# A change to a kernel

A Trainium2 kernel in raw Bass. Each change is traced through the code before it is run; then its result is given, and at the end why.

## The inputs

From the reference program:

~~~python
D_MODEL = 1024
BATCH = 1
SEQ = 256
DEPTH = 2
GRID_W = 64
CTX_LEN = 256
EPS = 1e-6
ROPE_BASE = 10000.0
ATTN_BLOCK = 128
A_HEADS = 4
A_DK = 128
A_DV = 128
A_WIDTH = A_HEADS * A_DK
HGRN_CHUNK = 16
B_HEADS = 4
B_HALF = 64
B_DV = 2 * B_HALF
B_WIDTH = B_HEADS * B_DV
EVEN_IN = 5 * A_WIDTH + 3 * B_WIDTH
C_HEADS = 16
C_KV_HEADS = 4
C_HEAD_DIM = 64
C_WINDOW = 128
ODD_IN = (C_HEADS + 2 * C_KV_HEADS) * C_HEAD_DIM
N_EXPERTS = 16
N_GROUPS = 4
EXPERTS_PER_GROUP = N_EXPERTS // N_GROUPS
TOP_K = 2
D_EXPERT = 1024
MOE_BLOCK = 128
N_EVEN = (DEPTH + 1) // 2
N_ODD = DEPTH // 2
F32 = jnp.float32
DEPTH_2 = 1
F_GROUP_W = 128
F_WIDTH = D_MODEL // 2
F_GROUPS = F_WIDTH // F_GROUP_W
D_INNER = (3 * D_MODEL) // 2
SSD_HEAD_DIM = 64
SSD_HEADS = D_INNER // SSD_HEAD_DIM
SSD_GROUPS = 4
D_STATE = 128
CONV_W = 3
CHUNK = 128
CONV_CH = D_INNER + 2 * SSD_GROUPS * D_STATE
N_BRANCH = 2
P_IN = F_WIDTH + D_INNER + CONV_CH + 2 * SSD_HEADS + N_BRANCH * D_MODEL
EC_FACTOR = 2
def setup_inputs(seed=0):
    out = dict(first_inputs(seed))
    for name, value in second_inputs(seed + 1).items():
        if name != "x":
            out[name + "_2"] = value
    return out
def setup_inputs(seed=0):
    import zlib
    import numpy as np
    out = dict(_drawn_inputs(seed))
    spreads = {}
    factors = {'hgrn_lb_logits': 3.872,
     'hgrn_onorm_g': 3.215,
     'swa_sink': 8.0,
     'norm_ffn_post_2': 4.029,
     'd_skip_2': 2.953}
    for name, (base, spread) in spreads.items():
        noise = np.random.default_rng([zlib.crc32(name.encode()), seed]).standard_normal(out[name].shape)
        drawn = base * np.exp(spread * noise) if base else spread * noise
        out[name] = __import__('jax').numpy.asarray(drawn.astype(out[name].dtype))
    for name, factor in factors.items():
        out[name] = (out[name] * factor).astype(out[name].dtype)
    return out
~~~

## The kernel

This version passes the check below. Parts that the changes do not touch are left out, as marked.

~~~python
import math
import numpy as np
import concourse.bass as bass
from concourse import mybir
P = 128
D = 1024
NS = 5
SLOT = 8 * 512
F32 = mybir.dt.float32
U32 = mybir.dt.uint32
I32 = mybir.dt.int32
F32R = mybir.dt.float32r
# ... lines 13 to 76 left out
        self.sem, self.base, self.step = sem, base, step
    def __call__(self, n):
        return self.sem, self.base + self.step * (n + 1)
class Signals:
    def __init__(self, nc):
        self.nc, self.idle, self.made = nc, {}, 0
    def new(self, name, by, step=1):
        idle = self.idle.setdefault(by, [])
        if idle:
            sem, base = idle.pop(0)
        else:
            self.made += 1
            sem, base = self.nc.alloc_semaphore(f"{name}_{self.made}"), 0
        sig = Sig(sem, base, step)
        sig.by = by
        return sig
# ... lines 93 to 97 left out
        self.eng, self.sem, self.n = eng, sem, 0
# ... lines 99 to 104 left out
    def settle(self, ins):
        self.add(ins)
        self.eng.wait_ge(self.sem, self.n)
class Pieces:
    def __init__(self):
        self.rows, self.at = [], {}
        self.slot, self.use, self.prev, self.order, self.count = [], [], [], [], {"pe": 0, "dve": 0}
    def add(self, key, src, by, k=8, width=512):
        self.at[key] = len(self.rows)
# ... lines 114 to 116 left out
    def place(self, slots, start, end, extra=(), once=(), first=0, going=None):
# ... lines 118 to 135 left out
def program(nc, I, out):
    pe, dve, act, pool, sp = nc.tensor, nc.vector, nc.scalar, nc.gpsimd, nc.sync
    S = Signals(nc)
    vs = Steps(dve, nc.alloc_semaphore("vector_step"))
    gs = Steps(pool, nc.alloc_semaphore("gpsimd_step"))
    met = {e: Steps(e, nc.alloc_semaphore(f"{n}_met")) for e, n in ((pe, "tensor"), (dve, "vector"), (act, "scalar"))}
# ... lines 142 to 152 left out
    def tile(name, words, at, dt=F32, parts=P):
# ... lines 154 to 162 left out
    X = fixed("X", 4 * D).rearrange("p (c d) -> p c d", c=4)
# ... lines 164 to 178 left out
    def bank(i, n=1):
        return PS[:, i * 512:(i + n) * 512]
    def room(name, words, at, dt=F32, parts=P):
# ... lines 182 to 199 left out
    def mm(o, l, r, start, stop, **kw):
        return pe.matmul(o, l, r, start=start, stop=stop, **kw)
    W = Pieces()
# ... lines 203 to 256 left out
    moe2 = len(W.rows)
# ... lines 258 to 264 left out
    end2 = len(W.rows)
    W.place(range(NS), 0, end0)
    W.place(range(NS), end0, end1, extra=(5, 6, 7, 10), first=moe1 + NS)
    W.place(range(3), end1, moe2)
    W.place((), moe2, end2, extra=(3, 4, 8, 11, 9), once=(9,), first=moe2 + 3, going=moe2 - 3)
# ... lines 270 to 275 left out
    def piece(key):
        n = W.at[key]
        s, (_, _, k, width) = W.slot[n], W.rows[n]
        a = ring_t[:, s * SLOT:(s + 1) * SLOT] if s < NS else wide_slots[s]
        return chunked(a[:, 0:k * width], k), n
# ... lines 281 to 285 left out
    def landed(n):
        return landed_sems[W.slot[n]], 16 * (W.use[n] + 1)
    def consumed(n):
        return used(W.order[n])
# ... lines 290 to 307 left out
    def sync_pieces(start, end):
        for n in range(start, end):
            src, by, k, width = W.rows[n]
            before = W.prev[n]
            if before is not None and W.rows[before][1] == "pe":
                sp.wait_ge(*consumed(before))
            elif before is not None:
                sp.wait_ge(*cut_low(last_unit[before]))
            dst, _ = piece(next_key[n])
            sp.dma_start(dst, src).then_inc(landed(n)[0], 16)
    next_key = {n: key for key, n in W.at.items()}
    class Cut:
# ... lines 320 to 337 left out
        def vector(self, i):
            if i >= self.n:
                return
            w, _ = self.weights(i)
# ... lines 342 to 344 left out
        def tensor_T(self, i, outs, parts, q):
# ... lines 346 to 348 left out
            for j, o in enumerate(outs):
                sl = slice(j * P, (j + 1) * P)
# ... lines 351 to 356 left out
        def tensor(self, i, outs, parts, q, first, last):
            h, l = (two(a) for a in self.bufs[i % len(self.bufs)])
            pe.wait_ge(*self.low(self.first + i))
            for o, (th, tl) in zip(outs, parts):
                for c in range(2):
# ... lines 362 to 364 left out
                    end = mm(o, tl(2 * q + c), h[:, c, :], False, e_)
            end.then_inc(self.done.sem, 1)
        def tensor_row(self, i, outs, parts, k):
# ... lines 368 to 373 left out
            for j, o in enumerate(outs):
                end = mm(o, xl, h[:, j, :], False, k == 7)
            end.then_inc(self.done.sem, 1)
# ... lines 377 to 380 left out
    def normed(chunks, shift, scale, U, HT, rs, squares, there=(), mod_there=()):
# ... lines 382 to 390 left out
        def of_bank(t):
            r = groups[t // 4]
            for j in range(2):
                k = 2 * (t % 4) + j
                yield (HT[:, k, 256 * r:256 * r + 256], bank(t)[:, 256 * j:256 * j + 256],
                       MT[:, k, scale + r:scale + r + 1], MT[:, k, shift + r:shift + r + 1])
        class stage:
            def scalar():
                if squares is not None:
                    for s in there:
                        act.wait_ge(*s)
                    for i, c in enumerate(chunks):
                        if i:
                            act.wait_ge(*squared(i - 1))
                        act.activation(squares, X[:, c, :], ACT.Square, accum_out=rs[:, i:i + 1]).then_inc(squared.sem, 1)
                act.wait_ge(*meant(0))
                act.activation(rs[:, 0:n], rs[:, 0:n], ACT.Sqrt).then_inc(rooted.sem, 1)
                act.wait_ge(*inverted(0))
                for i in range(1, n, 2):
                    act.mul(U[:, chunks[i], :], X[:, chunks[i], :], rs[:, i:i + 1]).then_inc(odd_made.sem, 1)
                act.wait_ge(*mod_kept(0))
                for t in range(1, nb, 2):
                    act.wait_ge(*turned(t))
                    for dst, src, by, plus in of_bank(t):
                        ins = act.activation(dst, src, ACT.Identity, bias=plus, scale=by)
                    ins.then_inc(odd.sem, 1)
            def vector_mean():
                if squares is not None:
# ... lines 419 to 422 left out
                dve.tensor_scalar(rs[:, 0:n], rs[:, 0:n], 1.0 / D, EPS, ALU.mult, ALU.add).then_inc(meant.sem, 1)
# ... lines 424 to 426 left out
            def vector_rows():
                dve.wait_ge(*rooted(0))
                dve.reciprocal(rs[:, 0:n], rs[:, 0:n]).then_inc(inverted.sem, 1)
                dve.wait_ge(*inverted(0))
                for i in range(0, n, 2):
                    dve.tensor_scalar(U[:, chunks[i], :], X[:, chunks[i], :], rs[:, i:i + 1], None, ALU.mult).then_inc(even_made.sem, 1)
            def vector_out():
                dve.wait_ge(*mod_kept(0))
                for t in range(0, nb, 2):
                    dve.wait_ge(*turned(t))
                    for dst, src, by, plus in of_bank(t):
                        ins = dve.tensor_scalar(dst, src, by, plus, ALU.mult, ALU.add)
# ... lines 439 to 468 left out
        S.retire(n if squares is not None else 0, squared)
# ... lines 470 to 482 left out
    h4 = lambda a: a.rearrange("p (h t) -> p h t", h=4)
    allc = (0, 1, 2, 3)
    mod_place = [room("mod_place", 1536, at) for at in (9984, 14336, 12032, 12032, 12032, 12032, 19456, 19456)]
    MODS = []
    for tag, half, bias, gains, dst, js in (
# ... lines 488 to 492 left out
        for h in range(2):
            MODS.append((tag, half, bias, gains, dst, js, h))
# ... lines 495 to 507 left out
    def mod_gpsimd(u):
        _, _, bias, gains, _, _, h = MODS[u]
        _, GB, br = mod_tiles(u)
        sl = slice(512 * h, 512 * h + 512)
# ... lines 512 to 522 left out
    def mod_tensor(u):
        tag, half, _, _, _, js, h = MODS[u]
        sums, _, br = mod_tiles(u)
        groups, whole = mod_banks(u)
        for j in js:
            w, n = piece((tag, j, h))
            pe.wait_ge(*landed(n))
            if j == js[0] and u:
                pe.wait_ge(*(mod_taken if u < 6 else mod_done)(u - 1))
            for c in range(8):
                q = c % 4
                last = mm(groups[32 * q:32 * q + 32, :], CP[:, half, c, 10 - 2 * j:42 - 2 * j], w[:, c, :],
                          j == js[0] and c < 4, j == js[-1] and c > 3, skip_group_check=True)
            last.then_inc(used.sem, 1)
            yield
# ... lines 538 to 546 left out
        yield
    def mod_vector(u):
        tag, _, _, _, dst, js, h = MODS[u]
        sums, GB, _ = mod_tiles(u)
        for _ in js:
            yield
        dve.wait_ge(*consumed(W.at[tag, js[-1], h]))
        dve.tensor_copy(sums, mod_banks(u)[0]).then_inc(mod_taken.sem, 1)
        o = MOD[:, 512 * h:512 * h + 512] if dst is None else GB
# ... lines 556 to 558 left out
        yield
    def mod_scalar(u):
        _, _, _, _, dst, js, h = MODS[u]
        _, GB, _ = mod_tiles(u)
        for _ in js:
            yield
        act.wait_ge(*mod_done(u))
        act.dma_start(dst[:, 512 * h:512 * h + 512], GB).then_inc(mod_out.sem, 16)
        yield
    def all_of(g):
        for _ in g:
            pass
    def in_turns(*parts):
        parts = list(parts)
        while parts:
            for g in list(parts):
                for _ in g:
                    break
                else:
                    parts.remove(g)
    c_in, consts_in, x_in = (S.new(n, "sp_q", 16) for n in ("c_in", "consts_in", "x_in"))
# ... lines 580 to 582 left out
    def front_sync():
        for n, name in enumerate(("c", "c_ctx", "c_2", "c_ctx_2")):
            v = I[name] if name in ("c_ctx", "c_ctx_2") else I[name][0]
            sp.dma_start(c_rows[8 * n:8 * n + 8, :], v.rearrange("(a b) -> a b", b=P)).then_inc(c_in.sem, 16)
        sp.dma_start(KC, I["consts"][:, 0:C_KEEP]).then_inc(consts_in.sem, 16)
        sp.dma_start(X[:, 0:2, :], I["x"][0].rearrange("(c p) d -> p c d", p=P)).then_inc(x_in.sem, 16)
        sp.dma_start(X[:, 2:4, :], I["ctx"][0].rearrange("(c p) d -> p c d", p=P)).then_inc(x_in.sem, 16)
        sync_pieces(0, end0)
    def front_tensor():
# ... lines 592 to 596 left out
        for u in range(2):
            all_of(mod_tensor(u))
# ... lines 599 to 604 left out
    def front_vector():
# ... lines 606 to 610 left out
        for half in range(2):
            for r in range(2):
                dve.tensor_copy(CP[:, half, :, 10 + r], CT[:, 16 * half + 8 * r:16 * half + 8 * r + 8]).then_inc(c_set.sem, 1)
        normed0.vector_mean()
        normed0.vector_rows()
        for u in range(2):
            all_of(mod_vector(u))
# ... lines 618 to 636 left out
    Q, FF, FB = (fm(room(n, 2048, 2048 * i)) for i, n in enumerate(("Q", "FF", "FB")))
    V = chunked(room("V", 2048, 6144), 4)
    lv = room("levels", 352, 8192)
    small_top[0] = 8
    lbr, on, lg, lb, oml, t8 = small(128), small(128), small(24), small(8), small(8), small(8)
# ... lines 642 to 661 left out
    def part_scalar(HT, HP, q):
        sl = slice(2 * q, 2 * q + 2)
        act.copy(HP[0][:, sl, :], HT[:, sl, :]).then_inc(part_high.sem, 1)
    def part_vector(HT, HP, q):
        sl = slice(2 * q, 2 * q + 2)
        dve.wait_ge(*part_high(q))
        dve.tensor_tensor(HP[1][:, sl, :], HT[:, sl, :], HP[0][:, sl, :].bitcast(F32), ALU.subtract).then_inc(part_low.sem, 1)
    def project_a_scalar():
# ... lines 670 to 677 left out
        for n in range(3):
# ... lines 679 to 683 left out
            for h in range(4):
                dst = (Q, FF, FB)[n][:, :, h, :]
                ins = act.activation(dst, chunked(bank(4 * (n % 2) + h), 4), ACT.Silu if n == 0 else ACT.Sigmoid)
# ... lines 687 to 694 left out
    def project_a_vector():
# ... lines 696 to 744 left out
        for c in allc:
            dve.tensor_copy(V[:, c, :], bank(4 + c)).then_inc(v_taken.sem, 1)
# ... lines 747 to 780 left out
    for d in range(2):
        recur.append({n: S.new(f"{n}_{d}", by) for by, names in (
            ("dve", ("diff", "weighed", "gathered", "grown", "o_taken", "left", "keyed", "s_taken")),
            ("act", ("end_exp", "exped", "grow_exp", "left_exp", "t_taken", "placed", "assembled")),
            ("pe", ("scored", "o_made", "t_made", "s_made"))) for n in names})
    def chunk_order(d):
        return ((2, 3, 0, 1), (3, 2, 1, 0))[d]
    def hgrn_bank(d, k):
        return bank(3 * d + k % 3)
    def halves(d):
        return (1, 0) if d == 0 else (0, 1)
    def level_bank(d, step, l):
        return hgrn_bank(d, 10 * step + max(l - 1, 0))
    def level_view(a, l):
        return a.rearrange("p (n s b) -> p n s b", s=2, b=64 >> l)
    def level_tiles(d, step, l):
        e2, _, ee, kk, qq, _, _, _ = hgrn_tiles[d]
# ... lines 798 to 800 left out
    def hgrn_vector(d):
        _, lt, _, _, _, A_, tA, Sf = hgrn_tiles[d]
        near_ = near_blocks[d]
        S_, et, R = h4(Sf), ets[d], recur[d]
        end = 127 if d == 0 else 0
        qs, ks = halves(d)
        def take_output(step):
            c = chunk_order(d)[step]
            b = hgrn_bank(d, 10 * step + 8)
# ... lines 810 to 816 left out
        def take_state(step):
            b = hgrn_bank(d, 10 * step + 9)
            dve.wait_ge(*R["s_made"](step))
            if step == 0:
                ins = dve.tensor_copy(Sf, b)
            else:
                dve.wait_ge(*R["end_exp"](step))
                for h in range(4):
                    ins = dve.scalar_tensor_tensor(out=S_[:, h, :], in0=S_[:, h, :], scalar=et[:, h:h + 1],
                                                   in1=h4(b)[:, h, :], op0=ALU.mult, op1=ALU.add)
            ins.then_inc(R["s_taken"].sem, 1)
        for step, c in enumerate(chunk_order(d)):
            Qf = Q[:, c, :, :].rearrange("p h t -> p (h t)")
            kt_, cum = keys_and_sums(d, c)
            yield
            for i in range(10):
# ... lines 833 to 836 left out
                if i < 7:
# ... lines 838 to 845 left out
                    e, _ = level_tiles(d, step, l)
# ... lines 847 to 862 left out
                if 4 <= i:
# ... lines 864 to 868 left out
                    if l == 2:
# ... lines 870 to 872 left out
                        ins = dve.tensor_tensor(h4(near_), h4(b), mask4, ALU.mult)
                    else:
                        dve.wait_ge(*R["gathered"](6 * step + l - 3))
                        ins = dve.copy_predicated(h4(near_), mask4.bitcast(U32), h4(b))
                    ins.then_inc(R["gathered"].sem, 1)
                if i == 7 and step < 3:
                    dve.tensor_tensor(h4(lt), h4(cum)[:, :, end:end + 1].to_broadcast([P, 4, P]), h4(cum),
                                      ALU.subtract).then_inc(R["left"].sem, 1)
                yield
# ... lines 882 to 886 left out
            yield
            yield
            yield
        take_output(3)
    def hgrn_scalar(d):
        _, lt, _, _, _, A_, tA, Sf = hgrn_tiles[d]
        et, R = ets[d], recur[d]
        end = 127 if d == 0 else 0
        qs, ks = halves(d)
        def place_far(step):
            b = h4(level_bank(d, step, 0))
# ... lines 898 to 902 left out
            for at, n in ((0, 64), (0, 32), (64, 32)):
                s_, t_ = slice(at + n * ks, at + n * ks + n), slice(at + n * qs, at + n * qs + n)
                ins = act.copy(h4(A_)[s_, :, t_], b[s_, :, t_])
            ins.then_inc(R["placed"].sem, 1)
        for step, c in enumerate(chunk_order(d)):
            _, cum = keys_and_sums(d, c)
            yield
            for i in range(10):
# ... lines 911 to 918 left out
                if i == 6 and step < 3:
                    if step:
                        act.wait_ge(*R["s_taken"](step - 1))
                    act.activation(et, h4(cum)[:, :, end], ACT.Exp).then_inc(R["end_exp"].sem, 1)
# ... lines 923 to 925 left out
                if i == 8 and step < 3:
                    act.wait_ge(*R["left"](step))
                    act.activation(lt, lt, ACT.Exp).then_inc(R["left_exp"].sem, 1)
                yield
            act.wait_ge(*R["gathered"](6 * step + 5))
            for i in range(4):
                sl = slice(32 * i, 32 * i + 32)
                ins = act.copy(h4(A_)[sl, :, sl], h4(near_blocks[d])[sl, :, :])
            ins.then_inc(R["assembled"].sem, 1)
            yield
            if step == 3:
                return
            yield
            act.wait_ge(*R["t_made"](step))
            act.copy(tA, hgrn_bank(d, 10 * step + 7)).then_inc(R["t_taken"].sem, 1)
            yield
    def hgrn_tensor(d):
# ... lines 943 to 954 stand in the diff
            yield
            for i in range(10):
                if 1 <= i < 9:
                    l = i - 1
                    if l > 4:
                        pe.wait_ge(*R["gathered"](6 * step + l - 5))
                    elif l == 4:
                        pe.wait_ge(*R["placed"](step))
                    elif step and l != 1:
                        pe.wait_ge(*R[("t_taken", "", "o_taken", "s_taken")[l]](step - 1))
# ... lines 965 to 970 left out
                    if l < 2:
                        n = 64 >> l
                        for at in range(0, P, 2 * n):
                            s_, t_ = slice(at + n * ks, at + n * ks + n), slice(at + n * qs, at + n * qs + n)
                            for h in range(4):
                                last = mm(h4(b)[s_, h, t_], h4(kl)[:, h, s_], h4(ql)[:, h, t_], True, True)
                    else:
                        for h in range(4):
                            for j in range(4):
# ... lines 980 to 987 stand in the diff
                pe.wait_ge(*R["gathered"](6 * step + 3))
                pe.wait_ge(*R["keyed"](step))
                for h in range(4):
                    last = pe.transpose(b[:, h, :], h4(lt)[:, h, :], ident)
                last.then_inc(R["t_made"].sem, 1)
                yield
            b = h4(hgrn_bank(d, 10 * step + 8))
            pe.wait_ge(*R["assembled"](step))
            if step:
                pe.wait_ge(*R["grown"](step - 1))
            for h in range(4):
                last = mm(b[:, h, :], h4(A_)[:, h, :], V[:, c, h * P:(h + 1) * P], True, step == 0)
                if step:
                    last = mm(b[:, h, :], h4(level_tiles(d, step, 6)[1])[:, h, :], S_[:, h, :], False, True)
            last.then_inc(R["o_made"].sem, 1)
# ... lines 1003 to 1022 stand in the diff
            pool.memset(hgrn_tiles[d][5], 0.0).then_inc(cleared.sem, 1)
# ... lines 1024 to 1032 stand in the diff
        R = recur[d]
        S.retire(4, R["o_taken"], R["o_made"])
        S.retire(28, R["diff"], R["weighed"], R["exped"])
        S.retire(24, R["gathered"])
        S.retire(32, R["scored"])
        S.retire(4, R["placed"], R["assembled"])
        S.retire(3, R["end_exp"], R["grown"], R["left"], R["keyed"], R["s_taken"], R["grow_exp"], R["left_exp"], R["t_taken"],
                 R["t_made"], R["s_made"])
# ... lines 1041 to 1055 left out
    def onorm_vector():
# ... lines 1057 to 1060 left out
        for c in allc:
            vs.add(dve.tensor_reduce(ss[:, 4 * c:4 * c + 4], h4(squares[c]), AX.X, ALU.add))
# ... lines 1063 to 1067 left out
        for c in allc:
            for h in range(4):
                sl = slice(h * P, (h + 1) * P)
# ... lines 1071 to 1085 left out
    hm = h4
# ... lines 1087 to 1100 left out
    NZ = XROWS // P
    def project_b_gpsimd():
# ... lines 1103 to 1107 left out
        for dst, n in [(XP, n) for n in range(NZ)] + [(YP, n) for n in range(16, NZ)]:
            pool.dma_start(dst[n * P:(n + 1) * P, :].rearrange("p (a b) -> p a b", a=4),
# ... lines 1110 to 1130 left out
    def project_b_vector():
        def rope(dst, i, b):
            dve.wait_ge(*rope_made(i))
            vs.add(dve.tensor_tensor(rope_t, b[:, 0:256], KC[:, C_SIN:C_SIN + 256], ALU.mult))
            vs.settle(dve.tensor_tensor(dst, dst, KC[:, C_COS:C_COS + 256], ALU.mult))
            dve.tensor_tensor(dst, dst, rope_t, ALU.add).then_inc(roped.sem, 1)
# ... lines 1137 to 1171 left out
    def part_vector2(q):
        sl = slice(2 * q, 2 * q + 2)
# ... lines 1174 to 1210 left out
    sts = [small(8) for _ in range(4)]
# ... lines 1212 to 1219 left out
    def staggered_turns(n, *stages):
        for i in range(n + len(stages) - 1):
# ... lines 1222 to 1224 left out
            yield
    def staggered(n, *stages):
        all_of(staggered_turns(n, *stages))
    def diff_tensor():
        def scores(u):
# ... lines 1230 to 1233 left out
            for m in range(2):
                pr = slice(64 * m, 64 * m + 64)
# ... lines 1236 to 1257 left out
    def diff_scalar():
        def exps(u):
            nk, st = keys_of(u // 4)[1], sts[u % 4]
            act.wait_ge(*maxed(u))
            for m in range(2):
                ins = act.activation(Pm[m][u % 4][:, 0:nk], bank(2 * (u % 2) + m)[:, 0:nk], ACT.Exp,
                                     bias=st[:, m:m + 1], scale=0.125, accum_out=st[:, 2 + m:3 + m])
# ... lines 1265 to 1276 left out
    def diff_vector():
# ... lines 1278 to 1299 left out
        def keep(u):
            if u % 4 == 3:
                dve.wait_ge(*valued(u))
                first = inv[:, 2 * u - 6:2 * u + 2].rearrange("p (h m) -> p h m", m=2)[:, :, 0:1]
                dve.tensor_tensor(h4(YB[:, u // 4, :]), h4(bank(6 + u // 4 % 2)), first.to_broadcast([P, 4, P]),
# ... lines 1305 to 1311 left out
        for c in allc:
            vs.add(dve.tensor_reduce(ss[:, 4 * c:4 * c + 4], h4(Pm[0][c]), AX.X, ALU.add))
# ... lines 1314 to 1318 left out
        for c in allc:
            for h in range(4):
                sl = slice(h * P, (h + 1) * P)
# ... lines 1322 to 1358 left out
    def wo_scalar():
# ... lines 1360 to 1365 left out
        for c in allc:
# ... lines 1367 to 1369 left out
            act.activation(SQ, X[:, c, :], ACT.Square, accum_out=XS[:, c:c + 1]).then_inc(x_squared.sem, 1)
    def wo_vector():
        for t in range(8):
            c, j = t // 2, 4 * (t % 2)
            sl = slice(c * P, (c + 1) * P)
# ... lines 1375 to 1382 left out
        for h in range(2):
            for q in range(4):
                cutW.vector(4 * h + q + 2)
            sl = slice(h * 512, h * 512 + 512)
# ... lines 1387 to 1407 left out
    def routed(layer, chunks, BL, zeroed, resume):
# ... lines 1409 to 1421 left out
        aff, sel, o1, o2, t1, t2, pos, blk, tt = (small(N) for _ in range(9))
# ... lines 1423 to 1425 left out
        cnt, inc, exc, ew, oe = (small(16) for _ in range(5))
# ... lines 1427 to 1479 left out
        def route_scalar():
            def rows(ts):
# ... lines 1482 to 1488 left out
            rows(range(2 * nch))
        def first_of_max(dst, val, weights, view, k):
            vs.settle(dve.tensor_reduce(red, view(val), AX.X, ALU.max))
            vs.settle(dve.tensor_tensor(view(dst), view(val), red.unsqueeze(2).to_broadcast([P, nch, k]), ALU.is_equal))
            vs.settle(dve.tensor_tensor(view(dst), view(dst), weights.unsqueeze(1).to_broadcast([P, nch, k]), ALU.mult))
            vs.settle(dve.tensor_reduce(red, view(dst), AX.X, ALU.max))
            vs.settle(dve.tensor_tensor(view(dst), view(dst), red.unsqueeze(2).to_broadcast([P, nch, k]), ALU.is_equal))
# ... lines 1496 to 1571 left out
        if wide:
# ... lines 1573 to 1576 left out
            hid = [room("hid", D, 16384 + D * i) for i in range(2)]
            yo = [room("yo", D, 18432 + D * i) for i in range(2)]
        else:
# ... lines 1580 to 1582 left out
            hid = [room("hid", 512, 4096 + 512 * i) for i in range(2)]
            yo = [room("yo", 512, 5120), tile("yo", 512, CP0)]
        order = (("g", 0), ("g", 1), ("u", 0), ("u", 1), ("d", 0), ("d", 1))
        class Blocks:
            def __init__(self, more):
                tag = f"more_{layer}_" if more else ""
# ... lines 1589 to 1592 left out
                self.xe_in = [new(f"xe_in_{i}", "sp_q" if more else "pool_q", 16) for i in range(2)]
# ... lines 1594 to 1599 left out
                if more:
                    self.piece_in = [new(f"piece_in_{i}", "sp_q", 16) for i in range(NS)]
# ... lines 1602 to 1608 left out
            def __getitem__(self, at):
                m, mt, h = at
                if not self.more:
                    w, n = piece((layer, m, mt, h))
                    return w, landed(n), consumed(n) if not wide else None
# ... lines 1614 to 1616 left out
            def unit(self, i):
                m, j = divmod(i, 24)
                w, there, _ = self[m, "gud"[j // 8], j // 4 % 2]
# ... lines 1620 to 1636 left out
        def wide_turn_scalar(B, t, dst, j):
            act.wait_ge(*B.turned(t))
            act.copy(dst[0][:, j:j + 4, :], chunked(bank(6 + t % 2), 4)).then_inc(B.high.sem, 1)
# ... lines 1640 to 1680 left out
        def wide_silu(B, m):
            act.wait_ge(*B.cut.through(B.first_unit(m, "g") + 7))
            for h in range(2):
                act.activation(hid[m % 2][:, h * 512:h * 512 + 512], bank(h), ACT.Silu).then_inc(B.silu.sem, 1)
        def wide_hidden(B, m):
            dve.wait_ge(*B.cut.through(B.first_unit(m, "u") + 7))
            for h in range(2):
                sl = slice(h * 512, h * 512 + 512)
                dve.wait_ge(*B.silu(2 * m + h))
                dve.tensor_tensor(hid[m % 2][:, sl], hid[m % 2][:, sl], bank(2 + h), ALU.mult).then_inc(B.hidden.sem, 1)
# ... lines 1691 to 1800 left out
        def narrow_pair(B, m, mt, T, b):
            for part in range(2):
                w, there, _ = B[m, mt, part]
# ... lines 1804 to 1830 left out
        def narrow_scalar(B, m):
            i = m % 2
            act.wait_ge(*B[m, "g", 1][2])
            act.activation(hid[i], bank(i), ACT.Silu).then_inc(B.silu.sem, 1)
# ... lines 1835 to 1841 left out
        def narrow_vector(B, m):
# ... lines 1843 to 1845 left out
            dve.tensor_tensor(hid[i], hid[i], bank(2 + i), ALU.mult).then_inc(B.hidden.sem, 1)
# ... lines 1847 to 1895 left out
        def more_sync(m):
            expert = nc.sync.value_load(OE[0:1, m:m + 1], min_val=0, max_val=15)
            if m > 1:
                sp.wait_ge(*(B2.turned(B2.turn_of(m - 2, "x") + 1) if wide else B2.x_turned(m - 2)))
            sp.dma_start(xe[m % 2][0:BL, :], XP[(m + 16) * BL:(m + 17) * BL, :]).then_inc(B2.xe_in[m % 2].sem, 16)
            for k, (mt, h) in enumerate(order):
                if k >= NS:
                    sp.wait_ge(*B2.let_go(m, k - NS))
                elif m:
                    sp.wait_ge(*B2.let_go(m - 1, k if k else NS))
# ... lines 1906 to 1952 left out
        R = [room("row", D, D * i) for i in range(2 * nch)]
# ... lines 1954 to 1979 left out
        def combine_scalar():
# ... lines 1981 to 1984 left out
            for i, c in enumerate(chunks):
# ... lines 1986 to 1988 left out
                act.activation(SQ, X[:, c, :], ACT.Square, accum_out=XS[:, c:c + 1]).then_inc(x_squared.sem, 1)
# ... lines 1990 to 2001 left out
        sp.wait_ge(*row_in[0 if layer else nch - 1](1))
# ... lines 2003 to 2009 left out
    mod_there, _, _ = routed(0, allc, P, xp_zero(2 * NZ - 17), (end0, moe1 + NS))
# ... lines 2011 to 2040 left out
    def qkv_tensor():
# ... lines 2042 to 2054 left out
        for u in range(14):
            w, n = piece(("qkv", u // 4 if u < 8 else 2))
            if u in (0, 4, 8):
                pe.wait_ge(*landed(n))
# ... lines 2059 to 2118 left out
    def window_tensor():
        def scores(p):
            qi, h, g, us = pair_of(p)
# ... lines 2122 to 2126 left out
        def turn(p):
            qi, h, g, us = pair_of(p)
# ... lines 2129 to 2135 left out
        def values(p):
            qi, h, g, us = pair_of(p)
# ... lines 2138 to 2148 left out
    def window_scalar():
        def exps(p):
            qi, h, g, us = pair_of(p)
# ... lines 2152 to 2158 left out
        def take(p):
            qi, h, g, us = pair_of(p)
# ... lines 2161 to 2166 left out
        def keep(p):
            qi, h, g, us = pair_of(p)
# ... lines 2169 to 2172 left out
    def window_vector():
        def biases(p):
            qi, h, g, us = pair_of(p)
# ... lines 2176 to 2185 left out
        def shares(p):
            qi, h, g, us = pair_of(p)
            st = sts[p % 4]
            dve.wait_ge(*exped(us[1]))
# ... lines 2190 to 2193 left out
        def take(p):
            qi, h, g, us = pair_of(p)
            if p % 2:
                dve.wait_ge(*turned(us[1]))
# ... lines 2198 to 2217 left out
    xc = (0, 1)
# ... lines 2219 to 2223 left out
    def owo_tensor():
# ... lines 2225 to 2227 left out
        for h in range(2):
            w, n = piece(("owo", h))
            pe.wait_ge(*landed(n))
# ... lines 2231 to 2234 left out
    def owo_scalar():
        ready_table(ACT.Sqrt)
        for c in xc:
# ... lines 2238 to 2240 left out
            act.activation(SQ, X[:, c, :], ACT.Square, accum_out=XS[:, c:c + 1]).then_inc(x_squared.sem, 1)
    def owo_vector():
# ... lines 2243 to 2245 left out
        for h in range(2):
            sl = slice(h * 512, h * 512 + 512)
            for c in xc:
                k = 2 * h + c
                dve.wait_ge(*(consumed(W.at["owo", h]) if c else projected(h)))
# ... lines 2251 to 2272 left out
    def wide_ring_sync():
# ... lines 2274 to 2276 left out
        sp.wait_ge(*mod_out(5))
# ... lines 2278 to 2290 left out
    def last_norm_scalar():
# ... lines 2292 to 2294 left out
        for i, c in enumerate((2, 3, 0, 1)):
# ... lines 2296 to 2299 left out
            act.activation(SQ, X[:, c, :], ACT.Square, accum_out=rs2[:, c:c + 1]).then_inc(x2_squared.sem, 1)
# ... lines 2301 to 2343 left out
    def conv_tensor():
        def convolve(i):
# ... lines 2346 to 2348 left out
            if i < 4:
                w, n = piece(("xbc", 4))
                if i == 0:
                    pe.wait_ge(*landed(n))
# ... lines 2353 to 2386 left out
        pe.wait_ge(*landed(n))
# ... lines 2388 to 2431 left out
    def conv_vector():
        def mix(i):
# ... lines 2434 to 2436 left out
            rows = [(a[:, 0:256].rearrange("p (r t) -> p r t", r=4), b[:, 0:256].rearrange("p (r t) -> p r t", r=4), 64)]
            if T == 512:
                rows.append((a[:, 256:512].rearrange("p (r t) -> p r t", r=1), b[:, 256:512].rearrange("p (r t) -> p r t", r=1), 256))
            dve.wait_ge(*conv_scaled(i))
            for av, bv, L in rows:
# ... lines 2442 to 2444 left out
            for av, bv, L in rows:
# ... lines 2446 to 2469 left out
        dve.wait_ge(*consumed(W.at["dt", 0]))
# ... lines 2471 to 2499 left out
    STATES = (("to", 0, 2, True), ("to", 1, 3, True), ("to", 0, 3, False), ("to", 1, 2, False), ("from", 0, 0, True),
# ... lines 2501 to 2521 left out
    def states_scalar():
        act.copy(unit_mask, ident)
        act.copy(far_mask, KC[:, C_NF:C_NF + 2 * P])
        for k, (_, d, c, _) in enumerate(STATES[0:2]):
# ... lines 2526 to 2529 left out
        for n in (4, 5):
            _, d, c, _ = STATES[into[n]]
# ... lines 2532 to 2536 left out
    def states_vector():
        def weigh(n):
            _, d, c, _ = STATES[into[n]]
# ... lines 2540 to 2615 left out
    def within_scalar(c):
        for u in range(12):
# ... lines 2618 to 2621 left out
            for hh in range(2):
                for d in range(2):
                    col = c * 48 + d * 24 + 2 * u + hh
                    sl = slice((hh * 2 + d) * P, (hh * 2 + d + 1) * P)
                    ins = act.activation(decay[v % 3][:, sl], bank(v % 3)[:, sl], ACT.Exp, bias=NA[:, col:col + 1])
            ins.then_inc(decay_exped.sem, 1)
    def within_vector(c):
        def weigh(u):
# ... lines 2630 to 2634 left out
            both = dd.rearrange("p (h d t) -> p h d t", h=2, d=2)
            vs.settle(dve.tensor_tensor(two(ww), both[:, :, 0, :], both[:, :, 1, :], ALU.add))
# ... lines 2637 to 2653 left out
    cut_mix = [[room("cut", 1024, at + 1024 * i, F32R) for i in range(2)] for at in (0, 2048, 19968)]
# ... lines 2655 to 2683 left out
    rs = small(8)
# ... lines 2685 to 2715 left out
    def four_there(h, c):
        return consumed(W.at["four", h]) if c else four_made(h)
# ... lines 2718 to 2722 left out
    def mix_tensor():
# ... lines 2724 to 2783 left out
        for h in range(2):
            w, n = piece(("four", h))
            pe.wait_ge(*landed(n))
# ... lines 2787 to 2813 left out
    def mix_scalar():
# ... lines 2815 to 2834 left out
        for c in xc:
# ... lines 2836 to 2838 left out
            act.activation(junk, Y2[:, c, :], ACT.Square, accum_out=rs[:, c:c + 1]).then_inc(y_squared.sem, 1)
        act.wait_ge(*y_scaled(0))
        act.activation(rs[:, 0:2], rs[:, 0:2], ACT.Sqrt).then_inc(y_rooted.sem, 1)
# ... lines 2842 to 2880 left out
        for c in xc:
# ... lines 2882 to 2884 left out
            act.activation(junk_out, SB[:, c, :], ACT.Square, accum_out=rs[:, c:c + 1]).then_inc(out_squared.sem, 1)
        act.wait_ge(*out_scaled(0))
        act.activation(rs[:, 0:2], rs[:, 0:2], ACT.Sqrt).then_inc(out_rooted.sem, 1)
        for c in xc:
# ... lines 2889 to 2891 left out
            act.activation(SQ, X[:, c, :], ACT.Square, accum_out=XS[:, c:c + 1]).then_inc(x_squared.sem, 1)
    def mix_vector():
# ... lines 2894 to 2904 left out
        def norm_y(c):
            dve.scalar_tensor_tensor(out=Y2[:, c, :], in0=Y2[:, c, :], scalar=rs[:, c:c + 1], in1=sn,
# ... lines 2907 to 2915 left out
        dve.tensor_scalar(rs[:, 0:2], rs[:, 0:2], 1.0 / 1536, EPS, ALU.mult, ALU.add).then_inc(y_scaled.sem, 1)
        dve.wait_ge(*y_rooted(0))
        vs.settle(dve.reciprocal(rs[:, 0:2], rs[:, 0:2]))
# ... lines 2919 to 2947 left out
        for j, n in enumerate(GATES):
# ... lines 2949 to 2951 left out
            sl = slice(n % 2 * 512, n % 2 * 512 + 512)
# ... lines 2953 to 2969 left out
        dve.tensor_scalar(rs[:, 0:2], rs[:, 0:2], 1.0 / D, EPS, ALU.mult, ALU.add).then_inc(out_scaled.sem, 1)
        dve.wait_ge(*out_rooted(0))
        vs.settle(dve.reciprocal(rs[:, 0:2], rs[:, 0:2]))
        dve.wait_ge(*gate_spread(0))
        for c in xc:
            vs.settle(dve.scalar_tensor_tensor(out=SB[:, c, :], in0=SB[:, c, :], scalar=rs[:, c:c + 1], in1=bank(0, 2),
# ... lines 2976 to 2989 left out
    rs, rw = small(8), small(256)
# ... lines 2991 to 2996 left out
    HH, HL = chunked(room("H_high", 2 * D, 13312, F32R), 2), [room("H_low", D, at, F32R) for at in (16640, 4096)]
# ... lines 2998 to 3002 left out
    hid = [X[:, 2 + i, :] for i in range(2)]
# ... lines 3004 to 3009 left out
        "logits", "affinity_turned", "places_turned", "xe_made", "sw_turned"))
    shifted, af_made, placed_, picked, sw_made = (S.new(n, "dve") for n in (
        "shifted", "affinities", "places", "picked", "sw_made"))
    ROW_BANKS, XE_BANKS = (1, 2, 3, 7), (0, 4, 5, 6, 1, 2, 3, 7)
    af_exped = S.new("affinity_exped", "act")
    even_taken, odd_taken = S.new("even_taken", "dve"), S.new("odd_taken", "act")
# ... lines 3016 to 3021 stand in the diff
        pool.wait_ge(*rw_set(0))
        pool.dma_start(chunked(rw, 8)[:, :, 0:16], I["w_router_2"][0].rearrange("(c p) e -> p c e", p=P)).then_inc(rw_in.sem, 16)
# ... lines 3024 to 3030 stand in the diff
            pe.wait_ge(*s)
        for k in range(8):
            q = k % 4
            last = mm(bank(0)[32 * q:32 * q + 32, 0:256], chunked(rw, 8)[:, k, :], HT2[:, k, :], k < 4, k > 3, skip_group_check=True)
        last.then_inc(parts_made.sem, 1)
        for t in range(4):
# ... lines 3037 to 3088 left out
    def choice_vector():
# ... lines 3090 to 3119 left out
        for t in range(4):
            c, g = divmod(t, 2)
            sl = slice(512 * g, 512 * g + 512)
# ... lines 3123 to 3150 left out
    ye_taken, summed = S.new("ye_taken", "act"), S.new("tokens_summed", "pe")
    gate_spread, gate_taken = S.new("gate_spread", "pe"), S.new("gate_taken", "dve")
    f_squared, f_scaled, f_rooted = S.new("f_squared", "act"), S.new("f_scaled", "dve"), S.new("f_rooted", "act")
    finished, out_stored = S.new("finished", "dve"), S.new("out_stored", "act_q", 16)
    def experts_tensor():
        def pair(b, T, g, j, mt):
            for part in range(2):
                both = [piece((2, 4 * g + k, mt, part)) for k in (j, j + 1)]
                for _, n in both:
# ... lines 3160 to 3165 stand in the diff
                            last = mm(bank(b + h)[32 * k:32 * k + 32, :], T[:, c, first:first + 32],
                                      w[:, i, 512 * h:512 * h + 512], c == 0, c == 7)
                            if i == 3 and h:
                                last.then_inc(used.sem, 1)
        for h in range(2):
            last = mm(bank(h), ident[0:12, 10:11].to_broadcast([12, P]), MOD[:, h * 512:h * 512 + 512], True, True)
        last.then_inc(gate_spread.sem, 1)
        for g in range(4):
# ... lines 3174 to 3182 left out
            for h in range(2):
                pe.wait_ge(*hidden(2 * g + h))
                for k in range(4):
                    last = pe.transpose(bank(6 + h)[:, k * P:(k + 1) * P], hid[i][:, h * 512 + k * P:h * 512 + (k + 1) * P], ident)
                last.then_inc(h_turned.sem, 1)
            pe.wait_ge(*h_taken(2 * g + 1))
            for j in (0, 2):
                pair(4, hidT[i], g, j, "d")
            if g == 0:
                pe.wait_ge(*gate_taken(0))
            for h in range(2):
# ... lines 3194 to 3200 stand in the diff
                act.wait_ge(*consumed(W.at[2, 4 * g + 3, "g", 1]))
                act.activation(hid[g % 2][:, h * 512:h * 512 + 512], bank(4 + h), ACT.Silu).then_inc(silu_.sem, 1)
            for h in range(2):
# ... lines 3204 to 3214 stand in the diff
            act.wait_ge(*finished(c))
            act.dma_start(out[0, c * P:(c + 1) * P, :], X[:, c, :]).then_inc(out_stored.sem, 16)
        act.wait_ge(*out_stored(1))
    def experts_vector():
        dve.wait_ge(*gate_spread(0))
        dve.tensor_copy(gate_row, bank(0, 2)).then_inc(gate_taken.sem, 1)
        for g in range(4):
            i = g % 2
            for h in range(2):
                t, sl = 2 * g + h, slice(h * 512, h * 512 + 512)
                dve.wait_ge(*consumed(W.at[2, 4 * g + 3, "u", 1]))
                dve.wait_ge(*silu_(t))
                dve.tensor_tensor(hid[i][:, sl], hid[i][:, sl], bank(6 + h), ALU.mult).then_inc(hidden.sem, 1)
# ... lines 3228 to 3234 stand in the diff
        dve.wait_ge(*gate_taken(0))
        for c in xc:
            vs.settle(dve.scalar_tensor_tensor(out=F2[:, c, :], in0=bank(2 * c, 2), scalar=rs[:, c:c + 1], in1=gate_row,
                                               op0=ALU.mult, op1=ALU.mult))
            dve.tensor_tensor(X[:, c, :], X[:, c, :], F2[:, c, :], ALU.add).then_inc(finished.sem, 1)
    experts_tensor()
# ... lines 3241 to 3261 left out
~~~

## The check

Each version is built for the chip and then run in the instruction-level simulator with its race detector on. The run must end, and the outputs must be finite and agree with the reference within bounds. A version can fail by a data race, a semaphore race, a deadlock, NaN or inf, wrong values, a read of memory that it has not written, or a refusal by the build. The simulator fills memory that was never written with NaN and refuses most reads of bytes that still belong to an earlier tile. The race detector takes semaphore waits and drains, with what follows from them, as order. Queue order serves between TensorE's matmuls and transposes, except in the row-tile case below; on another engine it does not order a compute instruction's write after an earlier compute instruction's read, whatever the distance. It also counts as data races, when nothing orders them, two engines on one PSUM bank and 32-partition quadrant, reads included; two matmuls from different row tiles of one tiling mode into one bank and quadrant; and two Pool instructions in which different Q7 cores both read or both write the same 16 partitions, the cores being counted from each operand's start partition. A wait on an engine's compute instruction covers its earlier compute instructions. Most reads of SBUF or PSUM bytes last written under another tensor's name are refused, padding included.

## Change 1, to the kernel above

~~~diff
--- before.py
+++ after.py
@@ -943,12 +943,6 @@
         _, lt, _, _, _, A_, tA, Sf = hgrn_tiles[d]
         S_, R = h4(Sf), recur[d]
         qs, ks = halves(d)
-        def make_state(step):
-            b = h4(hgrn_bank(d, 10 * step + 9))
-            pe.wait_ge(*R["t_taken"](step))
-            for h in range(4):
-                last = mm(b[:, h, :], h4(tA)[:, h, :], V[:, chunk_order(d)[step], h * P:(h + 1) * P], True, True)
-            last.then_inc(R["s_made"].sem, 1)
         for step, c in enumerate(chunk_order(d)):
             Qf = Q[:, c, :, :].rearrange("p h t -> p (h t)")
             kt_, _ = keys_and_sums(d, c)
@@ -980,8 +974,6 @@
                                 sl = slice(32 * j, 32 * j + 32)
                                 last = mm(b[sl, 32 * h:32 * h + 32], h4(kl)[:, h, sl], h4(ql)[:, h, sl], True, True)
                     last.then_inc(R["scored"].sem, 1)
-                if step and i == 1:
-                    make_state(step - 1)
                 yield
             if step < 3:
                 b = h4(hgrn_bank(d, 10 * step + 7))
@@ -1003,20 +995,17 @@
             yield
             if step == 3:
                 return
+            b = h4(hgrn_bank(d, 10 * step + 9))
+            pe.wait_ge(*R["t_taken"](step))
+            for h in range(4):
+                last = mm(b[:, h, :], h4(tA)[:, h, :], V[:, c, h * P:(h + 1) * P], True, True)
+            last.then_inc(R["s_made"].sem, 1)
             yield
-    def mods(one, us, at=None):
-        t = 0
+    def mods(one, us, turns=1):
         for u in us:
-            work = one(u)
-            left = True
-            while left:
-                if at is None or t % 14 in at:
-                    left = next(work, "end") != "end"
-                    if not left:
-                        break
-                t += 1
-                yield
-    BESIDE_LEVELS = (2, 3, 4, 5, 6, 7)
+            for _ in one(u):
+                for _ in range(turns):
+                    yield
     def hgrn_gpsimd():
         after_meeting(pool, 1)
         for d in range(2):
@@ -1024,9 +1013,9 @@
         for u in range(2, 6):
             mod_gpsimd(u)
     hgrn_gpsimd()
-    in_turns(hgrn_tensor(0), hgrn_tensor(1), mods(mod_tensor, range(2, 6), at=BESIDE_LEVELS))
-    in_turns(hgrn_vector(0), hgrn_vector(1), mods(mod_vector, range(2, 6), at=BESIDE_LEVELS))
-    in_turns(hgrn_scalar(0), hgrn_scalar(1), mods(mod_scalar, range(2, 6), at=BESIDE_LEVELS))
+    in_turns(hgrn_tensor(0), hgrn_tensor(1), mods(mod_tensor, range(2, 6), turns=2))
+    in_turns(hgrn_vector(0), hgrn_vector(1), mods(mod_vector, range(2, 6), turns=2))
+    in_turns(hgrn_scalar(0), hgrn_scalar(1), mods(mod_scalar, range(2, 6), turns=2))
     for eng in (pe, act, dve):
         meet(eng)
     for d in range(2):
@@ -3016,6 +3005,7 @@
     a3 = two(af)
     after_mix = met[pe].n
     norm3 = normed(xc, 6, 8, H, HT2, XS, None)
+    last_halves = S.new("last_halves", "sp_q", 16)
     def choice_gpsimd():
         after_meeting(pool, after_mix)
         pool.memset(rw, 0.0).then_inc(rw_set.sem, 1)
@@ -3024,7 +3014,14 @@
     def choice_sync():
         sync_pieces(moe2, moe2 + 3)
         after_meeting(sp, after_mix)
-        sync_pieces(moe2 + 3, end2)
+        sync_pieces(moe2 + 3, end2 - 2)
+        for half in range(2):
+            for n in (end2 - 2, end2 - 1):
+                if half == 0:
+                    sp.wait_ge(*consumed(W.prev[n]))
+                dst, _ = piece(next_key[n])
+                sl = slice(2 * half, 2 * half + 2)
+                sp.dma_start(dst[:, sl, :], W.rows[n][0][:, sl, :]).then_inc(last_halves.sem if half else landed(n)[0], 16)
     def choice_tensor():
         pe.wait_ge(*rw_in(0))
         for s in norm3.ready:
@@ -3160,6 +3157,8 @@
                     pe.wait_ge(*landed(n))
                 for i in range(4):
                     c = 4 * part + i
+                    if i == 2 and both[1][1] == end2 - 1:
+                        pe.wait_ge(*last_halves(1))
                     for h in range(2):
                         for k, (w, _) in zip((j, j + 1), both):
                             first = 32 * k if mt == "d" else 32 * (4 * g + k)
@@ -3194,7 +3193,8 @@
                 pe.wait_ge(*ye_taken(2 * g + h))
                 for c in xc:
                     last = mm(bank(2 * c + h), SWT[:, g, c * P:(c + 1) * P], YE[:, g, h * 512:h * 512 + 512], g == 0, g == 3)
-        last.then_inc(summed.sem, 1)
+                    if g == 3:
+                        last.then_inc(summed.sem, 1)
     def experts_scalar():
         for g in range(4):
             for h in range(2):
@@ -3204,11 +3204,12 @@
                 act.wait_ge(*consumed(W.at[2, 4 * g + 3, "d", 1]))
                 act.copy(YE[:, g, h * 512:h * 512 + 512], bank(4 + h)).then_inc(ye_taken.sem, 1)
         ready_table(ACT.Sqrt)
-        act.wait_ge(*summed(0))
-        for c in xc:
-            if c:
-                act.wait_ge(*f_squared(0))
-            act.activation(hid[0], bank(2 * c, 2), ACT.Square, accum_out=rs[:, c:c + 1]).then_inc(f_squared.sem, 1)
+        for h in range(2):
+            for c in xc:
+                k = 2 * h + c
+                act.wait_ge(*summed(k))
+                act.activation(hid[c][:, h * 512:h * 512 + 512], bank(2 * c + h), ACT.Square,
+                               accum_out=rs[:, k:k + 1]).then_inc(f_squared.sem, 1)
         act.wait_ge(*f_scaled(0))
         act.activation(rs[:, 0:2], rs[:, 0:2], ACT.Sqrt).then_inc(f_rooted.sem, 1)
         for c in xc:
@@ -3228,7 +3229,8 @@
             for h in range(2):
                 dve.wait_ge(*h_turned(2 * g + h))
                 dve.tensor_copy(hidT[i][:, 4 * h:4 * h + 4, :], chunked(bank(6 + h), 4)).then_inc(h_taken.sem, 1)
-        dve.wait_ge(*f_squared(1))
+        dve.wait_ge(*f_squared(3))
+        vs.settle(dve.tensor_tensor(rs[:, 0:2], rs[:, 0:2], rs[:, 2:4], ALU.add))
         dve.tensor_scalar(rs[:, 0:2], rs[:, 0:2], 1.0 / D, EPS, ALU.mult, ALU.add).then_inc(f_scaled.sem, 1)
         dve.wait_ge(*f_rooted(0))
         vs.settle(dve.reciprocal(rs[:, 0:2], rs[:, 0:2]))
~~~

### Trace

1. Hunks in order.
 - `hgrn_tensor`: `make_state` is removed from `i == 1` of the next step. The same four matmuls into `hgrn_bank(d, 10 * step + 9)` now stand at the end of the step, behind `t_taken(step)`, and raise `s_made`.
 - `mods`: the `at` filter becomes `turns`, and three `in_turns` calls pass `turns=2`.
 - `last_halves`: a new signal by `sp_q`, step 16.
 - `choice_sync`: pieces `end2 - 2` and `end2 - 1` load as two halves each.
 - `pair`: a PE wait on `last_halves(1)` at `i == 2`.
 - `summed`: four increments instead of one.
 - `experts_scalar`: four half-row Squares into `hid[c]` halves and `rs` columns 0 to 3.
 - `experts_vector`: waits `f_squared(3)`, then adds `rs[:, 2:4]` into `rs[:, 0:2]`.

2. State matmul, PSUM banks. For d=0, step 0, `10*0+9 = 9` gives bank 0; step 1 gives 19, bank 1; step 2 gives 29, bank 2. For d=1 the banks are 3, 4, 5. The previous tenant is k=6 at step 0, which is level 7 (`max(l-1,0)` = 6). Is it still being read? Levels 2 to 7 give six `gathered` per step, so level 7 is `6*step+5`. The ACT line `act.wait_ge(*R["gathered"](6 * step + 5))` precedes `assembled`, and PE has waited `assembled(step)` for the output matmul just ahead. Bank free.

3. The next tenant is k=12, level 3 of step 1, whose PE wait is `("t_taken", "", "o_taken", "s_taken")[l](step - 1)`, that is `s_taken(0)`. Level 0 (k=10) shares a bank with k=7 and waits `t_taken`; level 2 (k=11) shares with k=8 and waits `o_taken`. The new position lies before all of these on PE, so every guard still stands.

4. State operands. `tA` is written by ACT behind `t_made(step)`, and PE waits `t_taken(step)`. Could ACT's next `tA` copy overtake the state's read? That copy waits `t_made(step+1)`, incremented by PE after the state matmuls; the Trainium skill (TensorE) says matmuls complete in program order, and a wait covers earlier ones. `V[:, c, ...]` uses `c = chunk_order(d)[step]`, the same slice as before. `S_` is read by PE in the output and rewritten by `take_state` behind `s_made(step)`; output(step) still precedes state(step) on PE. Step 3 returns before the block, so `s_made` is still raised three times, agreeing with `S.retire(3, ...)`.

5. Does PE stall for ever at the new wait? Count segments between yields. Tensor: 0 start, 1–10 the loop, 11 transpose, 12 output, 13 state: 14. Scalar: 0, 1–10, 11 assembled, 12 empty, 13 `t_taken`: 14. Vector: 0, 1–10, 11, then two empty: 14. In round 13 PE waits for ACT's round 13, which needs `t_made` from PE round 11. ACT's d=0 segment comes first in that round, d=1 next, the mods last. No forward dependence there.

6. `mods` with `turns=2`. Each segment of `one(u)` is followed by two yields in all three engines. `mod_tensor` has len(js) piece segments and a final one; vector and scalar idle len(js) segments and then work. Unit u's vector and scalar work therefore falls in the same round as the tensor's final segment, on all three. Mods may now fall in rounds outside 2 to 7. Does a recurrence segment wait on a later round there?
 - PE segment 9 (l=7) waits `gathered(6s+2)`, that is level 4, DVE segment 7 (level 2 is tied to the first trip of `if 4 <= i`).
 - PE 11 waits `gathered(6s+3)` from DVE 8, and `keyed`. The DVE line for `keyed` is left out, but the vector's segments 12 and 13 are bare yields, so `keyed` can come no later than 11.
 - PE 12 waits `assembled` from ACT 11, which waits `gathered` from DVE 10.
 - ACT 9 waits `left` from DVE 8.
 Every wait looks to the same or an earlier round, and mods run last within each round on every engine, so a stalled mod never blocks something its own producer needs. Lines 538 to 546 are left out, but their pairing with `mod_vector` is unchanged.

7. Split load. The first pass of `half == 0` waits `consumed(W.prev[n])` and loads columns 0:2 of piece `end2 - 2` on its slot's own semaphore, then does likewise for `end2 - 1`. The half 1 DMAs write 2:4 of the same slots, on the same `sp` stream after those waits, so the earlier tenant's PE reads are finished. `landed(n)` still counts one increment of 16 per use. Can `end2 - 1`'s wait depend on the delayed second half of `end2 - 2`? PE waits for both pieces of a pair before using either, so they occupy different slots and that prev is an earlier piece. No cycle.

8. The reader. In `pair`, `w[:, i, ...]` has i 0 to 3; i = 0, 1 need half 0 (`landed`), i = 2, 3 need half 1. The condition `both[1][1] == end2 - 1` holds where the second piece is the last row. Lines 258 to 264 are left out, but `used` counts must follow consumption, so the last row is (2, 15, "d", 1): g=3, j=2, part 1, and `both[0]` is `end2 - 2`. The wait is base + 32. The Trainium skill (DMA) warns that intermediate counts of two DMAs sharing a semaphore prove nothing; here 32 is the total of exactly two DMAs, so it means both landed. The wait is not met by any other set of increments. Whether the semaphore handed out by `S.new` comes from an idle list is settled in left-out lines, with base carried along and the increments after `after_meeting(sp, after_mix)`.

9. `summed`. At g=3: h=0,c=0 bank 0, value 1; h=0,c=1 bank 2, value 2; h=1,c=0 bank 1, value 3; h=1,c=1 bank 3, value 4. ACT uses `k = 2*h + c` and reads `bank(2*c + h)`: the same order. While ACT squares bank 0, PE writes bank 2, then 1, then 3. Is one bank touched by both? No: each bank's last matmul (stop at g == 3) is the one carrying its increment, and nothing later on PE writes it. The d outputs stand in banks 4 and 5.

10. Square destinations. `hid[c]` halves are four disjoint regions, so dropping the wait `f_squared(0)` leaves no write-after-write. Is `hid[1]` (g=3) still being read? PE's transposes of `hid[i]` precede the summing matmuls, and `summed(0)` covers them; DVE's multiply into it precedes those through `hidden`. `hid[0]` was read at g=2, earlier still.

11. `rs` has 8 columns (`small(8)`); `accum_out` fills 0 to 3. Column 0 is c0h0, 1 is c1h0, 2 is c0h1, 3 is c1h1, so `rs[:, 0:2] + rs[:, 2:4]` gives each row's total over 1024 values, and `1.0 / D` fits. `f_squared(3)` means all four Squares are complete. `vs.settle` waits before `tensor_scalar` reads the sum, answering the Trainium skill's warning (VectorE) that the drain does not make a same-engine read-after-write safe. DVE's later read of `bank(2 * c, 2)` follows `f_rooted`, hence all four `summed`.

12. Weighing. No fault was found. The riskiest new access is PE's read of columns 2:4 of the last two pieces, closed by `pe.wait_ge(*last_halves(1))` at 32; next is the earlier state matmul, closed by the `assembled` wait. What remains open is confined to left-out lines (semaphore reuse, piece order). The forecast is a pass.

Verdict before the run: it passes the check (chance of passing: 88 in 100).

### Result

The version passed the check. It also gave the right result on a Trainium2 chip.

## Why change 1 passed

A near version failed with a semaphore race:

~~~text
SemaphoreRace: PE (I-22921) waits for semaphore $105 piece_landed_0 >= 1008, which can be met by SP (I-21763) (incremented it to 1008) and also by SP (I-21766) (incremented it to 1024): on hardware the wait may pass after either.
~~~

From that version to this one:

~~~diff
--- before.py
+++ after.py
@@ -3006,4 +3006,5 @@
     after_mix = met[pe].n
     norm3 = normed(xc, 6, 8, H, HT2, XS, None)
+    last_halves = S.new("last_halves", "sp_q", 16)
     def choice_gpsimd():
         after_meeting(pool, after_mix)
@@ -3021,5 +3022,5 @@
                 dst, _ = piece(next_key[n])
                 sl = slice(2 * half, 2 * half + 2)
-                sp.dma_start(dst[:, sl, :], W.rows[n][0][:, sl, :]).then_inc(landed(n)[0], 16)
+                sp.dma_start(dst[:, sl, :], W.rows[n][0][:, sl, :]).then_inc(last_halves.sem if half else landed(n)[0], 16)
     def choice_tensor():
         pe.wait_ge(*rw_in(0))
@@ -3158,6 +3159,5 @@
                     c = 4 * part + i
                     if i == 2 and both[1][1] == end2 - 1:
-                        for _, n in both:
-                            pe.wait_ge(landed(n)[0], landed(n)[1] + 16)
+                        pe.wait_ge(*last_halves(1))
                     for h in range(2):
                         for k, (w, _) in zip((j, j + 1), both):
~~~

The change breaks most easily where one piece is loaded by two DMAs. Each half of the last two pieces is its own `sp.dma_start`, and PE waits for the first half by `landed(n)` while the second is in flight. The line `then_inc(last_halves.sem if half else landed(n)[0], 16)` keeps this right: the piece's own semaphore gets one increment of 16 for that use, and only the first half can meet PE's wait. The second halves count on `last_halves`, where `pe.wait_ge(*last_halves(1))` asks for base + 32, the total of exactly two DMAs.

The near version put both halves on `landed(n)[0]` and later waited for `landed(n)[1] + 16`. Its message shows PE waiting for `piece_landed_0 >= 1008` while SP increments it to 1008 and then to 1024. These are likely the first and second half of one of the two pieces. The deciding rule comes from the message and from the Trainium skill's DMA page: two DMAs in flight that share a semaphore can fill each other's count, since each engine adds its own +1. 1008 may therefore pass with first-half bytes missing. On a chip that would mean a stale weight read; that was not run.

The trace in hindsight. The forecast was right. Step 8 decided it: it set base + 32 as the total of exactly two DMAs and cited the warning on shared semaphores, while step 7 supplied "`landed(n)` still counts one increment of 16 per use". The bank, segment, `summed` and `rs` counts recompute as stated. Step 8 took the piece order from left-out lines, step 7 the kind of the earlier tenant, and step 6 the place of `keyed`. The pass settles these for the simulator, and the right result on a chip agrees; the reuse of semaphores through `S.new` is likewise borne out.

To carry over. When one load is split into several DMAs that may be in flight together, check that no wait for the first part counts a semaphore that a later part also increments, unless that increment is ordered after the wait or after the increments that the wait counts; a wait for the full total of a separate semaphore is sound.
